# A change to a kernel

A Trainium2 kernel in Tile. Each change is traced through the code before it is run; then its result is given, and at the end why.

## The inputs

From the reference program:

~~~python
D_MODEL = 1024
BATCH = 1
SEQ = 256
DEPTH = 1
HEAD_DIM = 64
SWA_Q_HEADS = 8
SWA_KV_HEADS = 2
SWA_GROUP = SWA_Q_HEADS // SWA_KV_HEADS
WINDOW = 128
FOX_HEADS = 8
Q_BLOCK = 128
N_EXPERTS = 32
TOP_K = 4
D_FF = D_MODEL
SWIGLU_LIMIT = 7.0
SWIGLU_ALPHA = 1.702
EXPERT_BLOCK = 256
LN_EPS = 1e-5
DEEPNORM_ALPHA = (2.0 * DEPTH) ** 0.25
DEEPNORM_BETA = (8.0 * DEPTH) ** -0.25
SWA_Q_W = SWA_Q_HEADS * HEAD_DIM
SWA_KV_W = SWA_KV_HEADS * HEAD_DIM
FOX_W = FOX_HEADS * HEAD_DIM
IN_SPLITS = (SWA_Q_W, SWA_KV_W, SWA_KV_W, FOX_W, FOX_W, FOX_W, FOX_HEADS, D_MODEL, D_MODEL)
IN_WIDTH = sum(IN_SPLITS)
kernel_name = 'hybrid_swa_sink_fox_moe_deepnorm'
_drawn_inputs = setup_inputs
def setup_inputs(seed: int = 0) -> dict:
    key = jax.random.key(seed)
    ks = jax.random.split(key, 20)
    beta = DEEPNORM_BETA
    def dense(k, shape, fan_in, scale=1.0):
        return jax.random.normal(k, shape, jnp.float32) * (scale * fan_in ** -0.5)
    kin = jax.random.split(ks[0], len(IN_SPLITS))
    in_scales = (1.0, 1.0, beta, 1.0, 1.0, beta, 1.0, 1.0, 1.0)
    w_in = jnp.concatenate([dense(kin[i], (DEPTH, D_MODEL, w), D_MODEL, in_scales[i]) for i, w in enumerate(IN_SPLITS)], axis=-1)
    return {
        'x': jax.random.normal(ks[1], (BATCH, SEQ, D_MODEL), jnp.float32),
        'w_in': w_in,
        'b_forget': 2.0 + 4.0 * jax.random.uniform(ks[2], (DEPTH, FOX_HEADS), jnp.float32),
        'sink': 0.5 * jax.random.normal(ks[3], (DEPTH, SWA_KV_HEADS, SWA_GROUP), jnp.float32),
        'w_proj_swa': dense(ks[4], (DEPTH, SWA_Q_W, D_MODEL), SWA_Q_W, beta),
        'w_proj_fox': dense(ks[5], (DEPTH, FOX_W, D_MODEL), FOX_W, beta),
        'w_out': dense(ks[6], (DEPTH, D_MODEL, D_MODEL), D_MODEL, beta),
        'ln1_g': 1.0 + 0.02 * jax.random.normal(ks[7], (DEPTH, D_MODEL), jnp.float32),
        'ln1_b': 0.02 * jax.random.normal(ks[8], (DEPTH, D_MODEL), jnp.float32),
        'w_router': dense(ks[9], (DEPTH, D_MODEL, N_EXPERTS), D_MODEL),
        'b_router': 0.01 * jax.random.normal(ks[10], (DEPTH, N_EXPERTS), jnp.float32),
        'w_gate_up': dense(ks[11], (DEPTH, N_EXPERTS, D_MODEL, 2 * D_FF), D_MODEL, beta),
        'b_gate_up': 0.01 * jax.random.normal(ks[12], (DEPTH, N_EXPERTS, 2 * D_FF), jnp.float32),
        'w_down': dense(ks[13], (DEPTH, N_EXPERTS, D_FF, D_MODEL), D_FF, beta),
        'b_down': 0.01 * jax.random.normal(ks[14], (DEPTH, N_EXPERTS, D_MODEL), jnp.float32),
        'ln2_g': 1.0 + 0.02 * jax.random.normal(ks[15], (DEPTH, D_MODEL), jnp.float32),
        'ln2_b': 0.02 * jax.random.normal(ks[16], (DEPTH, D_MODEL), jnp.float32),
    }
def setup_inputs(seed=0):
    import zlib
    import numpy as np
    out = dict(_drawn_inputs(seed))
    spreads = {}
    factors = {'b_forget': 41.224,
     'sink': 24.195,
     'b_router': 6.54,
     'b_gate_up': 26.253,
     'b_down': 8.0,
     'ln2_g': 8.11,
     'ln2_b': 8.14}
    for name, (base, spread) in spreads.items():
        noise = np.random.default_rng([zlib.crc32(name.encode()), seed]).standard_normal(out[name].shape)
        drawn = base * np.exp(spread * noise) if base else spread * noise
        out[name] = __import__('jax').numpy.asarray(drawn.astype(out[name].dtype))
    for name, factor in factors.items():
        out[name] = (out[name] * factor).astype(out[name].dtype)
    return out
~~~

## The kernel

This version passes the check below. Parts that the changes do not touch are left out, as marked.

~~~python
import math
from contextlib import ExitStack
import numpy as np
import concourse.bass as bass
import concourse.tile as tile
from concourse import mybir
from concourse.bass import ds
F32 = mybir.dt.float32
F32R = mybir.dt.float32r
I32 = mybir.dt.int32
AF = mybir.ActivationFunctionType
OP = mybir.AluOpType
AX = mybir.AxisListType
ET = mybir.EngineType
PSUM = bass.MemoryType.PSUM
P = 128
D = 1024
T = 256
NE = 32
CAP = 64
NEXTRA = T // CAP - 1
NSLOT = 16
OVER = 12
REST = 10
SMALL = 20
EPS = 1e-5
ALPHA = 2.0 ** 0.25
BIG = 1.0e30
QA, KA, VA, QF, KF, VF, FL, GA, GF, WIN = 0, 512, 640, 768, 1280, 1792, 2304, 2312, 3336, 4360
def layer(tc, x, w_in, b_forget, sink, w_proj_swa, w_proj_fox, w_out, ln1_g, ln1_b, w_router, b_router,
# ... lines 31 to 33 left out
    w_gate_up, w_down = w_gate_up[0], w_down[0]
    pe, act, dve, pool, sp = nc.tensor, nc.scalar, nc.vector, nc.gpsimd, nc.sync
    def row_bcast(ap, n):
        return bass.AP(tensor=ap.tensor, offset=ap.offset, ap=[[0, P], [1, n]])
    with ExitStack() as ctx:
        per = ctx.enter_context(tc.tile_pool(name="per", bufs=1))
        slot_of = [4, 5, 1, 0, 7, 8, 2, 3, 9, 6]
        small = ExitStack()
        slots = {i: small.enter_context(tc.tile_pool(name=f"slot{i}", bufs=1, side="right")) for i in reversed(slot_of)}
        ctx.enter_context(tc.manual_schedule())
        def slot_tile(i, dt=F32):
            return slots[i].tile([P, 4096], dt, name="w", tag="w")
        h_perm = per.tile([P, 2, 8, P], F32, name="h_perm")
        ident = per.tile([P, P], F32, name="ident")
        bT = per.tile([P, 8, 2, NE], F32, name="bT")
        iota_s = per.tile([P, CAP], F32, name="iota_s")
        posm = per.tile([P, 2, NE], F32, name="posm")
        gate = per.tile([P, 2, NE], F32, name="gate")
        novf = per.tile([1, 1], I32, name="novf")
        oexp = per.tile([1, NSLOT], I32, name="oexp")
        ooff = per.tile([P, NSLOT], F32, name="ooff")
        cnt = per.tile([P, NE], F32, name="cnt")
        ones = per.tile([P, P], F32, name="ones")
        eps = per.tile([P, 1], F32, name="eps")
        gcol = per.tile([P, 2, 8], F32, name="gcol")
        warm = per.tile([P, 1], F32, name="warm")
        tri = per.tile([P, P], F32, name="tri")
        alpha_i = per.tile([P, P], F32, name="alpha_i")
        gb = per.tile([P, 2, D], F32, name="gb")
        top = per.tile([P, 2, 8], F32, name="top")
        mask = per.tile([P, 2, NE], F32, name="mask")
        sel = per.tile([P, 2, 4, NE], F32, name="sel")
        def carve(tl, state, shape):
            n = int(np.prod(shape))
            v = tl[:, state[0]:state[0] + n]
            state[0] += n
            assert state[0] <= 4096
            names = "abcd"[:len(shape)]
            if len(shape) > 1:
                v = v.rearrange("p (" + " ".join(names) + ") -> p " + " ".join(names),
                                **{k: s for k, s in zip(names, shape)})
            return v
        flip = [0]
        def evac(dst, src, scale=None):
            flip[0] ^= 1
            if flip[0]:
                act.activation(dst, src, AF.Copy, scale=1.0 if scale is None else scale)
            elif scale is None:
                dve.tensor_copy(dst, src)
            else:
                dve.tensor_scalar(dst, src, scale, None, op0=OP.mult)
        def table(func):
            act.activation(warm, eps, func)
        def split(hi, lo, src):
            act.activation(hi, src, AF.Copy)
            dve.tensor_tensor(lo, src, hi.bitcast(F32), op=OP.subtract)
        items = [("G", 0, q) for q in range(4)]
        for e in range(1, NE):
            items += [("G", e, q) for q in range(4)] + [("D", e - 1, q) for q in range(2)]
        items += [("D", NE - 1, q) for q in range(2)]
        where, nxt, big = {}, [0], []
        def fetch(kind, e, q, r, n=1):
            src, m = (w_gate_up, 2) if kind == "G" else (w_down, 4)
            src = src[e].rearrange("a (p c) n -> p (a c) n", c=8)[:, m * q:m * q + m * n, :]
            sp.dma_start(r.rearrange("p (c n) -> p c n", c=m * n), src)
        def fetch_last(k, r):
            src = w_down[NE - 1].rearrange("(p c) n -> p c n", c=8)[:, :, 512 * k:512 * k + 512]
            dst = r.rearrange("p (c n) -> p c n", c=8)
            cuts = (0, 2, 4, 6, 7, 8) if k else (0, 4, 6, 7, 8)
            for c0, c1 in zip(cuts, cuts[1:]):
                sp.dma_start(dst[:, c0:c1], src[:, c0:c1])
        def big_tile():
            return big[nxt[0] // 2 % 5].tile([P, 2 * 4096], F32, name="ww", tag="ww")
        def load_next(n=1):
            while n > 0 and nxt[0] < len(items):
                i = nxt[0]
                kind, e, q = items[i]
                if i < SMALL:
                    where[kind, e, q] = slot_tile(slot_of[i % 10])
                    fetch(kind, slice(e, e + 1), q, where[kind, e, q])
                    m = 1
                else:
                    if not big:
                        small.close()
                        for u in reversed(range(5)):
                            big.append(ctx.enter_context(tc.tile_pool(name=f"two{u}", bufs=1, side="right")))
                        big.reverse()
                    r = big_tile()
                    for a in range(2):
                        where[kind, e, q + a] = r[:, 4096 * a:4096 * a + 4096]
                    if i + 2 < len(items):
                        fetch(kind, slice(e, e + 1), q, r, 2)
                    else:
                        for k in range(2):
                            fetch_last(k, where[kind, e, k])
                    m = 2
                nxt[0] += m
                n -= m
# ... lines 132 to 146 left out
        with tc.tile_pool(name="hd", bufs=1) as hd:
            x_sb = hd.tile([P, 2, D], F32, name="x_sb")
            for t in range(2):
                sp.dma_start(x_sb[:, t], x[t * P:(t + 1) * P])
            wr = hd.tile([P, 8, NE], F32, name="wr")
            brt = hd.tile([P, NE], F32, name="brt")
            lnr = hd.tile([16, P], F32, name="lnr")
            SUBS = [[(KA, 128)], [(VA, 128), (FL, 8)], [(QA, 128), (QA + 256, 128)], [(QA + 128, 128), (QA + 384, 128)]]
# ... lines 155 to 157 left out
            def load_in(i):
                r = waits[i % 3 if i < 12 else i % 2]
                n = sum(m for _, m in SUBS[i])
                raws[i] = []
                o = 0
                for n0, m in SUBS[i]:
                    dst = r[:, 8 * o:8 * (o + m)].rearrange("p (c n) -> p c n", n=m)
                    sp.dma_start(dst, w_in_v[:, :, n0:n0 + m])
                    raws[i].append(dst)
                    o += m
            p2_ctx = ExitStack()
            with ExitStack() as at_ctx:
                at_pool = ExitStack()
                at = at_pool.enter_context(tc.tile_pool(name="at", bufs=1))
                pjp = at_ctx.enter_context(tc.tile_pool(name="pj", bufs=2, space=PSUM))
                scp = at_ctx.enter_context(tc.tile_pool(name="sc", bufs=3, space=PSUM))
                tpp = at_ctx.enter_context(tc.tile_pool(name="tp", bufs=3, space=PSUM))
# ... lines 175 to 184 left out
                bfb = at.tile([P, 8], F32, name="bfb")
                sp.dma_start(bfb, row_bcast(b_forget, 8))
                snk = at.tile([P, 8], F32, name="snk")
                sp.dma_start(snk, row_bcast(sink, 8))
                dve.tensor_scalar(tri, jp, 0.0, None, op0=OP.is_ge)
                neg1 = at.tile([P, P], F32R, name="neg1")
                act.activation(neg1, ones, AF.Copy, scale=-1.0)
                odd = at.tile([P, 2], F32, name="odd")
# ... lines 193 to 195 left out
                v = at.tile([P, 2, 640], F32, name="v")
                cau = at.tile([P, 2, P], F32, name="cau")
                swa = at.tile([P, 3, P], F32, name="swa")
# ... lines 199 to 208 left out
                LF = at.tile([P, 2, 2, P], F32, name="S", bufs=2)
                pool.memset(LF, 0.0)
                x_v = x_sb.rearrange("p t (i c) -> p t c i", c=8)
                def turn_x(t, c0):
                    pt = (tpp if t else pjp).tile([P, 4, P], F32, name="tp" if t else "pj")
                    for c in range(4):
                        pe.transpose(pt[:, c, :], x_v[:, t, c0 + c, :], ident)
                    cs = slice(c0, c0 + 4)
                    split(xh[:, cs, t * P:(t + 1) * P], xl[:, cs, t * P:(t + 1) * P], pt)
# ... lines 218 to 238 left out
                def projT(i, dst, scale=None):
                    hi, lo = hls[i]
                    n = hi.shape[2] // P
                    pt = pjp.tile([P, 2, T], F32, name="pj")
                    for j in range(n):
                        cs = slice(j * P, (j + 1) * P)
                        for c in range(8):
                            pe.matmul(pt[:, j, :], hi[:, c, cs], xh[:, c, :], start=c == 0, stop=False)
                            pe.matmul(pt[:, j, :], hi[:, c, cs], xl[:, c, :], start=False, stop=False)
                            pe.matmul(pt[:, j, :], lo[:, c, cs], xh[:, c, :], start=False, stop=c == 7)
                    evac(dst, pt if n > 1 else pt[:, 0], scale)
                def projN(i, dst):
                    hi, lo = hls[i]
                    n = hi.shape[2]
                    pt = pjp.tile([P, 2, 256], F32, name="pj")
                    for t in range(2):
                        ts = slice(t * P, (t + 1) * P)
                        for c in range(8):
                            pe.matmul(pt[:, t, :n], xh[:, c, ts], hi[:, c, :], start=c == 0 and t == 0, stop=False)
                            pe.matmul(pt[:, t, :n], xh[:, c, ts], lo[:, c, :], start=False, stop=False)
                            pe.matmul(pt[:, t, :n], xl[:, c, ts], hi[:, c, :], start=False, stop=c == 7 and t == 1)
                    for d, c0, c1 in dst:
                        evac(d, pt[:, :, c0:c1])
                fl = at.tile([P, 2, 8], F32, name="fl")
# ... lines 263 to 273 left out
                lf = at.tile([P, 2, 8], F32, name="lf")
                z, az, e1, u1, ln_u, d1, m1 = [at.tile([P, 2, 8], F32, name=f"lf{i}") for i in range(7)]
# ... lines 276 to 291 left out
                cum = at.tile([P, 2, 384], F32R, name="cum")
                cq = at.tile([P, 2, 8], F32, name="cq")
                def cums():
                    pt = tpp.tile([P, 2, T], F32, name="tp")
# ... lines 296 to 299 left out
                    hi = at.tile([P, 2, T], F32R, name="S", bufs=2)
                    act.activation(hi, pt, AF.Copy)
                    even = hi.bitcast(F32)
                    lo = at.tile([P, 2, T], F32, name="PT")
# ... lines 304 to 308 left out
                    pq = tpp.tile([P, 2, 8], F32, name="tp")
# ... lines 310 to 317 left out
                nsnk = at.tile([P, 8], F32, name="nsnk")
                dve.tensor_scalar(nsnk, snk, -1.0, None, op0=OP.mult)
                st, PTs = {}, {}
                PTb.append(at.tile([P, 2, 384], F32, name="PT"))
                def scores(i):
# ... lines 323 to 325 left out
                    sc = [scp.tile([P, 384], F32, name="sc") for _ in range(2)]
# ... lines 327 to 336 left out
                    S = at.tile([P, 2, 384], F32, name="S", bufs=2)
                    mx = at.tile([P, 2, 2], F32, name="mx", bufs=2)
                    sm = at.tile([P, 2, 2], F32, name="sm", bufs=2)
# ... lines 340 to 359 left out
                    if not fox:
                        es = at.tile([P, 2, 2], F32, name="es", bufs=2)
# ... lines 362 to 370 left out
                def transposes(i):
                    S, PT = st[i], PTb[i % 2]
                    for s in range(2):
                        pt = tpp.tile([P, 384], F32, name="tp")
                        for b in range(3):
                            pe.transpose(pt[:, b * P:(b + 1) * P], S[:, s, b * P:(b + 1) * P], ident)
                        act.activation(PT[:, s], pt, AF.Copy)
                    PTs[i] = PT
                def pv(i):
                    fox, j = divmod(i, 4)
                    PT = PTs[i]
                    yt = tpp.tile([P, T], F32, name="tp")
                    for b, (o0, o1, c0) in enumerate(((0, 256, 0), (128, 256, 256))):
                        for s in range(2):
                            vc = 128 + 64 * (2 * j + s) if fox else 64 * s
                            pe.matmul(yt[64 * s:64 * s + 64, o0:o1], v[:, b, vc:vc + 64],
                                      PT[:, s, c0:c0 + o1 - o0], start=b == 0, stop=b == 1)
                    split(yh[:, fox, j], yl[:, fox, j], yt)
                hl, more2 = {}, []
                def split_u(u):
# ... lines 391 to 400 left out
                    else:
                        w_r = p2.tile([P, 2, 512], F32R, name="w_r", bufs=5)
# ... lines 403 to 406 left out
                for i in range(10):
# ... lines 408 to 419 left out
                    if i == 0:
                        pt = tpp.tile([P, 8, 2 * NE], F32, name="tp")
# ... lines 422 to 444 left out
                    if i == 8:
                        at_pool.close()
                        p2 = p2_ctx.enter_context(tc.tile_pool(name="p2", bufs=1))
# ... lines 448 to 455 left out
            xp = ctx.enter_context(tc.tile_pool(name="xp", bufs=2, space=PSUM))
            gp = ctx.enter_context(tc.tile_pool(name="gp", bufs=2, space=PSUM))
            accp = ctx.enter_context(tc.tile_pool(name="acc", bufs=1, space=PSUM))
            def acc_tiles():
                return [[accp.tile([P, 512], F32, name=f"acc{t}{k}") for k in range(2)] for t in range(2)]
            wb = hd.tile([P, 8, NE], F32, name="wb")
            gnat = hd.tile([P, 2, 8], F32, name="gnat")
            sums = hd.tile([P, 2, NE], F32, name="sums")
            lower = acc_tiles()
            banks = {(0, n0): lower[n0 // 2][n0 % 2] for n0 in range(4)}
            for i in range(2):
                banks[1, i] = gp.tile([P, 512], F32, name="G")
                banks[1, 2 + i] = xp.tile([P, 512], F32, name="X")
            def mix_lo(n0):
                ns = slice(2 * n0, 2 * n0 + 2)
                dve.tensor_tensor(xl[:, ns], raw_f[:, ns], xh[:, ns].bitcast(F32), op=OP.subtract)
# ... lines 472 to 498 left out
            mv = hd.tile([P, 2, 2], F32, name="mv")
            stt = [hd.tile([P, 2, 6], F32, name=f"stt{t}") for t in range(2)]
            rs = hd.tile([P, 2], F32, name="rs")
            nm = hd.tile([P, 2], F32, name="nm")
            OH0 = hd.tile([P, 2, 2, CAP], F32, name="OH0")
            tix = hd.tile([P, 2, 8], mybir.dt.uint32, name="tix")
            iota_e = hd.tile([P, NE], F32, name="iota_e")
            lgN = hd.tile([P, 2, NE], F32, name="lgN")
            shf = hd.tile([P, 2, NE], F32, name="shf")
            pool.iota(iota_e, pattern=[[1, NE]], base=0, channel_multiplier=0, allow_small_or_imprecise_dtypes=True)
            def out_proj(c, t, k):
                ts = slice(t * P, (t + 1) * P)
                hi, lo = hl[16 + 2 * c + k]
                for a, w in ((xh, hi), (xh, lo), (xl, hi)):
                    pe.matmul(po[t][k], a[:, c, ts], w, start=c == 0 and a is xh and w is hi, stop=c == 7 and a is xl)
            def residual(t, k):
                ks = slice(512 * k, 512 * k + 512)
                dve.scalar_tensor_tensor(r[:, t, ks], r[:, t, ks], ALPHA, po[t][k], op0=OP.mult, op1=OP.add)
                dve.bn_stats(stt[t][:, k], r[:, t, ks])
                if k:
                    dve.bn_aggr(mv[:, t], stt[t])
                    act.activation(rs[:, t:t + 1], mv[:, t, 1:2], AF.Sqrt, bias=eps)
            def shift(t):
                dve.reciprocal(rs[:, t:t + 1], rs[:, t:t + 1])
                dve.scalar_tensor_tensor(nm[:, t:t + 1], mv[:, t, 0:1], -1.0, rs[:, t:t + 1], op0=OP.mult, op1=OP.mult)
                dve.scalar_tensor_tensor(shf[:, t], sums[:, 0], nm[:, t:t + 1], sums[:, 1], op0=OP.mult, op1=OP.add)
            def normed(t):
                for k in range(2):
                    act.activation(h_perm[:, t].rearrange("p c i -> p i c")[:, 64 * k:64 * k + 64],
                                   r[:, t, 512 * k:512 * k + 512].rearrange("p (i c) -> p i c", c=8),
                                   AF.Identity, bias=nm[:, t:t + 1], scale=rs[:, t:t + 1])
            hT = {}
            def turn(t, k, eng):
                pt = gp.tile([P, 4, P], F32, name="G")
                for c in range(4):
                    pe.transpose(pt[:, c, :], r[:, t, (4 * k + c) * P:(4 * k + c + 1) * P], ident)
                hT[t, k] = p2.tile([P, 4, P], F32, name="hT", bufs=2)
                if eng is act:
                    act.activation(hT[t, k], pt, AF.Copy)
                else:
                    dve.tensor_copy(hT[t, k], pt)
            lg = {}
            def logits(t, k):
                if k == 0:
                    lg[t] = accp.tile([P, NE], F32, name="acc00")
                for c in range(4):
                    pe.matmul(lg[t], hT[t, k][:, c, :], wr[:, 4 * k + c, :], start=k + c == 0, stop=k == 1 and c == 3)
            def choice(t):
                dve.scalar_tensor_tensor(lgN[:, t], lg[t], rs[:, t:t + 1], shf[:, t], op0=OP.mult, op1=OP.add)
                dve.max(top[:, t], lgN[:, t])
                dve.max_index(tix[:, t], top[:, t], lgN[:, t])
                shp = [P, 4, NE]
                dve.tensor_tensor(sel[:, t], iota_e[:, None, :].to_broadcast(shp),
                                  tix[:, t, :4, None].to_broadcast(shp), op=OP.is_equal)
                dve.tensor_reduce(mask[:, t], sel[:, t].rearrange("p k e -> p e k"), axis=AX.X, op=OP.add)
            def positions(t):
                pt = accp.tile([P, NE], F32, name="acc01")
                if t:
                    pe.matmul(pt, ones, mask[:, 0], start=True, stop=False)
                pe.matmul(pt, tri, mask[:, t], start=not t, stop=True)
                dve.tensor_mul(posm[:, t], pt, mask[:, t])
                dve.tensor_tensor(OH0[:, t], iota_s[:, None, :].to_broadcast([P, 2, CAP]),
                                  posm[:, t, 0:2, None].to_broadcast([P, 2, CAP]), op=OP.is_equal)
            def gather0(t, h):
                for c in range(4):
                    pe.matmul(pg[h][:, c, :], h_perm[:, t, 4 * h + c, :], OH0[:, t].rearrange("p a s -> p (a s)"),
                              start=t == 0 and c == 0, stop=t == 1 and c == 3)
            for c in range(4):
# ... lines 567 to 570 left out
                if c == 0:
                    pt = gp.tile([P, 16], F32, name="G")
# ... lines 573 to 578 left out
                if c == 2:
                    pt = gp.tile([P, 2 * NE], F32, name="G")
# ... lines 581 to 608 left out
            pg = [xp.tile([P, 4, 2 * CAP], F32, name="X") for _ in range(2)]
# ... lines 610 to 624 left out
        with tc.tile_pool(name="mo", bufs=1) as mo:
            b_dn = mo.tile([NE, D], F32, name="rows")
            act.dma_start(b_dn, b_down[0])
            mo.tile([P, 8, P], F32, name="G_sb")
            for _ in range(2):
                mo.tile([P, 4, 2, CAP], F32, name="tb", bufs=2)
            xTs, GTs, aTs, Ds = {}, {}, {}, {}
            NB = NEXTRA * NE
            lst = mo.tile([P, 2, NSLOT], F32, name="lst")
            def overflow_list():
                w = mo.tile([P, 5, NB], F32, name="aT", bufs=2)
                incl, ovf, hit, num = w[:, 0], w[:, 1], w[:, 2], w[:, 3:5]
                nth = mo.tile([P, 1], F32, name="nth")
                found = mo.tile([P, 2], F32, name="found")
# ... lines 639 to 653 left out
            def overflow_offsets():
                pt = xp.tile([P, 2, NSLOT], F32, name="X")
                pe.matmul(pt, ones, lst, start=True, stop=True)
                dve.tensor_copy(oexp, pt[0:1, 0])
                act.activation(ooff, pt[:, 1], AF.Copy)
            def onehot(g):
                OH = mo.tile([P, 2, 2, CAP], F32, name="OH")
                shp = [P, 2, 2, CAP]
                dve.tensor_tensor(OH, iota_s[:, None, None, :].to_broadcast(shp),
                                  posm[:, :, 2 * g:2 * g + 2, None].to_broadcast(shp), op=OP.is_equal)
                return OH
            def gather(g, OH, c0):
                if c0 == 0:
                    xTs[g] = mo.tile([P, 8, 2, CAP], F32, name="xTe", bufs=2)
                pt = xp.tile([P, 4, 2 * CAP], F32, name="X")
                for c in range(4):
                    for t in range(2):
                        pe.matmul(pt[:, c, :], h_perm[:, t, c0 + c, :], OH[:, t].rearrange("p a s -> p (a s)"),
                                  start=t == 0, stop=t == 1)
                dve.tensor_copy(xTs[g][:, c0:c0 + 4].rearrange("p c a s -> p c (a s)"), pt)
            def weighted(pos, gcol):
                OHg = mo.tile([P, 2, 2, CAP], F32, name="OHg")
                for t in range(2):
                    dve.tensor_scalar(OHg[:, t], iota_s[:, None, :].to_broadcast([P, 2, CAP]), pos[:, t],
                                      gcol[:, t], op0=OP.is_equal, op1=OP.mult)
                return OHg
            def paired(e):
                OHg = mo.tile([P, 2, 2, CAP], F32, name="OHg")
                for i in range(2):
                    for t in range(2):
                        dve.tensor_scalar(OHg[:, t, i], iota_s, posm[:, t, e + i:e + i + 1], gate[:, t, e + i:e + i + 1],
                                          op0=OP.is_equal, op1=OP.mult)
                return OHg
            def scatter(OHg):
                GT = mo.tile([P, T], F32, name="GT", bufs=2)
                pt = xp.tile([P, T], F32, name="X")
                for t in range(2):
                    pe.transpose(pt[:, t * P:(t + 1) * P], OHg[:, t].rearrange("p k s -> p (k s)"), ident)
                act.activation(GT, pt, AF.Copy)
                return GT
            def up_proj(xT_e, weights):
                G = [gp.tile([P, 512], F32, name="G") for _ in range(2)]
                for c in range(8):
                    if c % 2 == 0:
                        w = weights("G", c // 2).rearrange("p (c n) -> p c n", c=2)
                    for hf in range(2):
                        for k in range(2):
                            n0 = k * 1024 + hf * 512
                            pe.matmul(G[hf][64 * k:64 * k + 64, :], xT_e[:, c, :], w[:, c % 2, n0:n0 + 512],
                                      start=c == 0, stop=c == 7)
                G_sb = mo.tile([P, 8, P], F32, name="G_sb")
                for hf in range(2):
                    dst = G_sb.rearrange("q c p -> q p c")[:, 64 * hf:64 * hf + 64]
                    src = G[hf].rearrange("q (p c) -> q p c", c=8)
                    if hf:
                        dve.tensor_copy(dst, src)
                    else:
                        act.activation(dst, src, AF.Copy)
                return G_sb
            def swiglu(G_sb, bias):
                aT = mo.tile([P, 8, CAP], F32, name="aT", bufs=2)
                for c0 in (0, 4):
                    pt = xp.tile([P, 4, 2, CAP], F32, name="X")
                    for c in range(4):
                        pe.transpose(pt[:, c].rearrange("p k s -> p (k s)"), G_sb[:, c0 + c, :], ident)
                    tb = mo.tile([P, 4, 2, CAP], F32, name="tb", bufs=2)
                    sg = mo.tile([P, 4, CAP], F32, name="sg", bufs=2)
                    dve.tensor_tensor(tb, pt, bias[:, c0:c0 + 4, :, None].to_broadcast([P, 4, 2, CAP]), op=OP.add)
                    dve.tensor_scalar(tb, tb, 7.0, None, op0=OP.min)
                    act.activation(sg, tb[:, :, 0, :], AF.Sigmoid, scale=1.702)
                    dve.tensor_scalar(tb[:, :, 1, :], tb[:, :, 1, :], -7.0, 1.0, op0=OP.max, op1=OP.add)
                    dve.tensor_mul(tb[:, :, 1, :], tb[:, :, 1, :], tb[:, :, 0, :])
                    dve.tensor_mul(aT[:, c0:c0 + 4], tb[:, :, 1, :], sg)
                return aT
            def down(aT, weights):
                pt = xp.tile([P, 512], F32, name="X")
                for c in range(8):
                    if c % 4 == 0:
                        w = weights("D", c // 4).rearrange("p (c n) -> p c n", c=4)
                    for k in range(2):
                        pe.matmul(pt[64 * k:64 * k + 64, :], aT[:, c, :], w[:, c % 4, k * 512:(k + 1) * 512],
                                  start=c == 0, stop=c == 7)
                return pt
            def halves(pt):
                D_sb = mo.tile([P, 512], F32, name="D_sb")
                act.activation(D_sb[:, :256], pt[:, :256], AF.Copy)
                dve.tensor_copy(D_sb[:, 256:], pt[:, 256:])
                return D_sb
            def stacked(dst, pt):
                n = dst.shape[1] // 2
                act.activation(dst[:, :n], pt[0][:64, :n], AF.Copy)
                dve.tensor_copy(dst[:, n:], pt[1][64:, :n])
            def combine(GT, D_sb, first=False):
                for t in range(2):
                    for k in range(2):
                        r = slice(64 * k, 64 * k + 64)
                        pe.matmul(acc[t][k], GT[r, t * P:(t + 1) * P], D_sb[r, :], start=first, stop=False)
            def overflow():
                w2 = big_tile()
                ws = [w2[:, 4096 * i:4096 * i + 4096] for i in range(2)]
                with tc.For_i(0, n_ov, 1) as i:
                    e = nc.values_load(oexp[0:1, ds(i, 1)], engines=(ET.SP, ET.DVE), min_val=0, max_val=NE - 1)
                    def weights(kind, q):
                        fetch(kind, ds(e, 1), q, ws[q % 2])
                        return ws[q % 2]
                    pos = mo.tile([P, 2, 1], F32, name="opos")
                    gcol = mo.tile([P, 2, 1], F32, name="ogate")
                    bcol = mo.tile([P, 8, 2], F32, name="obias")
                    dve.tensor_tensor(pos, posm[:, :, ds(e, 1)], ooff[:, None, ds(i, 1)].to_broadcast([P, 2, 1]),
                                      op=OP.subtract)
                    dve.tensor_copy(gcol, gate[:, :, ds(e, 1)])
                    dve.tensor_copy(bcol[:, :, :, None], bT[:, :, :, ds(e, 1)])
                    OH = mo.tile([P, 2, CAP], F32, name="sg", bufs=2)
                    xT_e = mo.tile([P, 8, P], F32, name="G_sb")[:, :, :CAP]
                    for t in range(2):
                        dve.tensor_scalar(OH[:, t], iota_s, pos[:, t], None, op0=OP.is_equal)
                    pt = xp.tile([P, 8, CAP], F32, name="X")
                    for c in range(8):
                        for t in range(2):
                            pe.matmul(pt[:, c, :], h_perm[:, t, c, :], OH[:, t], start=t == 0, stop=t == 1)
                    dve.tensor_copy(xT_e, pt)
                    aT = swiglu(up_proj(xT_e, weights), bcol)
                    GT = scatter(weighted(pos, gcol))
                    combine(GT, halves(down(aT, weights)))
            def ln2_rows(rows):
                for a in range(2):
                    for k in range(2):
                        cs = slice(512 * k, 512 * k + 512)
                        pt = xp.tile([P, 512], F32, name="X")
                        pe.matmul(pt, ones[NE * a:NE * a + 1, :], rows[NE * a:NE * a + 1, cs], start=True, stop=True)
                        act.activation(gb[:, a, cs], pt, AF.Copy)
            xTs[0] = mo.tile([P, 8, 2, CAP], F32, name="xTe", bufs=2)
            for c in range(8):
                dst, src = xTs[0][:, c].rearrange("p a s -> p (a s)"), pg[c // 4][:, c % 4]
                if c < 4:
                    dve.tensor_scalar(dst, src, gcol[:, 0, c:c + 1], gcol[:, 1, c:c + 1], op0=OP.mult, op1=OP.add)
                else:
                    act.activation(dst, src, AF.Identity, scale=gcol[:, 0, c:c + 1], bias=gcol[:, 1, c:c + 1])
            gx = mo.tile([P, 2, 4], F32, name="gx")
            gs = mo.tile([P, 2], F32, name="gs")
            for t in range(2):
                dve.tensor_scalar(gx[:, t], top[:, t, :4], top[:, t, 0:1], None, op0=OP.subtract)
                act.activation(gx[:, t], gx[:, t], AF.Exp, accum_out=gs[:, t:t + 1])
            table(AF.Sigmoid)
            dve.reciprocal(gs, gs)
            for t in range(2):
                dve.tensor_scalar(gx[:, t], gx[:, t], gs[:, t:t + 1], None, op0=OP.mult)
                dve.tensor_mul(sel[:, t], sel[:, t], gx[:, t, :, None].to_broadcast([P, 4, NE]))
                dve.tensor_reduce(gate[:, t], sel[:, t].rearrange("p k e -> p e k"), axis=AX.X, op=OP.add)
            for a, op in ((0, OP.mult), (1, OP.add)):
                for t in range(2):
                    dve.tensor_tensor(h_perm[:, t], h_perm[:, t], gb[:, a].rearrange("p (i c) -> p c i", c=8), op=op)
            last = NE - 1
            hv = h_perm.rearrange("p t c i -> p t i c")
            for e in range(NE):
                g = e // 2
                if e < last - 1:
                    OHg = weighted(posm[:, :, e:e + 1], gate[:, :, e:e + 1])
                if e % 2 == 0 and e + 2 <= last:
                    OH = onehot(g + 1)
                if e == last - 1:
                    GTs[e] = scatter(paired(e))
                G_sb = up_proj(xTs[g][:, :, e % 2, :], lambda kind, q: where[kind, e, q])
                load_next({2: 0, 3: 10, OVER: 2}.get(e, 4))
                if e > 1 and e != OVER + 1:
                    combine(GTs[e - 2], Ds[e - 2], e == 2)
                if e == REST + 1:
                    ln2_rows(rows)
                if e == REST:
                    pt = xp.tile([P, T], F32, name="X")
                    for t in range(2):
                        pe.transpose(pt[:NE, t * P:(t + 1) * P], gate[:, t], ident)
                    gateT = mo.tile([NE, T], F32, name="sg", bufs=2)
                    act.activation(gateT, pt[:NE], AF.Copy)
                    for t in range(2):
                        for k in range(2):
                            pe.matmul(acc[t][k], alpha_i, hv[:, t, 64 * k:64 * k + 64, :], start=False, stop=False)
                    for t in range(2):
                        for k in range(2):
                            pe.matmul(acc[t][k], gateT[:, t * P:(t + 1) * P], b_dn[:, k * 512:(k + 1) * 512],
                                      start=False, stop=False)
                    rows = mo.tile([NE + 1, D], F32, name="rows")
                    act.dma_start(rows[0:1], ln2_g)
                    act.dma_start(rows[NE:], ln2_b)
                if e < last - 1:
                    GTs[e] = scatter(OHg)
                if 2 * (g + 1) <= last:
                    gather(g + 1, OH, 4 * (e % 2))
                if e == last - 1:
                    pair = mo.tile([P, D], F32, name="rows")
                aTs[e] = swiglu(G_sb, bT[:, :, :, e])
                if e == last:
                    table(AF.Sqrt)
                if e:
                    pt = down(aTs[e - 1], lambda kind, q: where[kind, e - 1, q])
                    load_next(0 if e == 2 else 2)
                    if e < last:
                        Ds[e - 1] = halves(pt)
                    else:
                        stacked(pair[:64], [pt, pt])
                if e == 0:
                    pt = xp.tile([P, NE], F32, name="X")
                    for t in range(2):
                        pe.matmul(pt, ones, mask[:, t], start=t == 0, stop=t == 1)
                    act.activation(cnt, pt, AF.Copy)
                    overflow_list()
                if e == OVER:
                    overflow_offsets()
                    combine(GTs[e - 1], Ds[e - 1])
                    n_ov = nc.values_load(novf, min_val=0, max_val=NSLOT - 1)
                    with tc.If(n_ov > 0):
# ... lines 865 to 867 left out
            mv = mo.tile([P, 2, 2], F32, name="mv2")
            rs = mo.tile([P, 2], F32, name="rs2")
            nm = mo.tile([P, 1], F32, name="nm2")
            stt = mo.tile([P, 2, 2, 6], F32, name="stt2")
            cs = [slice(512 * k, 512 * k + 512) for k in range(2)]
            def stats(t, k):
                dve.bn_stats(stt[:, t, k], acc[t][k])
                if k == 1:
                    dve.bn_aggr(mv[:, t], stt[:, t])
                    act.activation(rs[:, t:t + 1], mv[:, t, 1:2], AF.Sqrt, bias=eps)
            def half_down(k, pt, c0, c1):
                w = where["D", last, k].rearrange("p (c n) -> p c n", c=8)
                for c in range(c0, c1):
                    for j in range(2):
                        pe.matmul(pt[j][64 * j:64 * j + 64, :256], aTs[last][:, c, :], w[:, c, 256 * j:256 * j + 256],
                                  start=c == 0, stop=c == 7)
                if c1 == 8:
                    stacked(pair[64:, 512 * k:512 * k + 512], pt)
            def pair_combine(k):
                for t in range(2):
                    pe.matmul(acc[t][k], GTs[last - 1][:, t * P:(t + 1) * P], pair[:, 512 * k:512 * k + 512],
                              start=False, stop=True)
            half_down(0, [gp.tile([P, 512], F32, name="G") for _ in range(2)], 0, 8)
            pt = [xp.tile([P, 512], F32, name="X") for _ in range(2)]
            half_down(1, pt, 0, 2)
            pair_combine(0)
            stats(0, 0)
            stats(1, 0)
            half_down(1, pt, 2, 8)
            pair_combine(1)
            def scaled(t, k):
                dve.scalar_tensor_tensor(y[:, t, cs[k]], acc[t][k], mv[:, t, 0:1], gb[:, 0, cs[k]],
                                         op0=OP.subtract, op1=OP.mult)
            def shifted(t, k):
                dve.scalar_tensor_tensor(y[:, t, cs[k]], y[:, t, cs[k]], rs[:, t:t + 1], gb[:, 1, cs[k]],
                                         op0=OP.mult, op1=OP.add)
                sp.dma_start(out[t * P:(t + 1) * P, cs[k]], y[:, t, cs[k]])
            stats(0, 1)
            stats(1, 1)
            dve.reciprocal(rs[:, 0:1], rs[:, 0:1])
            dve.scalar_tensor_tensor(nm, mv[:, 0, 0:1], -1.0, rs[:, 0:1], op0=OP.mult, op1=OP.mult)
            act.activation(y[:, 0, cs[1]], acc[0][1], AF.Identity, bias=nm, scale=rs[:, 0:1])
            for a, op in ((0, OP.mult), (1, OP.add)):
                pool.tensor_tensor(y[:, 0, cs[1]], y[:, 0, cs[1]], gb[:, a, cs[1]], op=op)
            scaled(0, 0)
            dve.reciprocal(rs[:, 1:2], rs[:, 1:2])
            shifted(0, 0)
            for k in range(2):
                scaled(1, k)
                shifted(1, k)
            act.dma_start(out[0:P, cs[1]], y[:, 0, cs[1]])
_INS = ['x', 'w_in', 'b_forget', 'sink', 'w_proj_swa', 'w_proj_fox', 'w_out', 'ln1_g', 'ln1_b', 'w_router', 'b_router',
        'w_gate_up', 'b_gate_up', 'w_down', 'b_down', 'ln2_g', 'ln2_b']
_OUTS = [((1, T, D), 'float32')]
def kernel(**inputs):
# ... lines 923 to 926 left out
    from concourse.bass_utils import run_bass_kernel_spmd as _run
    nc = _bacc.Bacc("TRN2", target_bir_lowering=False, num_devices=1, dynamic_dma_scratch_size=1024)
    arrays, args = {}, []
    for name in _INS:
        a = _np.ascontiguousarray(inputs[name])
        arrays[f"in_{name}_dram"] = a
        args.append(nc.dram_tensor(f"in_{name}_dram", a.shape, _mybir.dt.from_np(a.dtype), kind="ExternalInput").ap())
    for i, (shape, dtype) in enumerate(_OUTS):
        dt = _mybir.dt.from_np(_np.dtype(dtype))
        args.append(nc.dram_tensor(f"out_{i}_dram", shape, dt, kind="ExternalOutput").ap())
# ... lines 937 to 941 left out
~~~

## The check

Each version is built for the chip and then run in the instruction-level simulator with its race detector on. The run must end, and the outputs must be finite and agree with the reference within bounds. A version can fail by a data race, a semaphore race, a deadlock, NaN or inf, wrong values, a read of memory that it has not written, or a refusal by the build. The simulator fills memory that was never written with NaN and refuses most reads of bytes that still belong to an earlier tile. Tile gives a tile its slot at its first write; tiles of one tag take their slots in the order in which the code first writes them, while other ready work may be reordered; a deadlock over slots is found when the kernel is built.

## Change 1, to the kernel above

~~~diff
--- before.py
+++ after.py
@@ -88,20 +88,22 @@
             act.activation(hi, src, AF.Copy)
             dve.tensor_tensor(lo, src, hi.bitcast(F32), op=OP.subtract)
         items = [("G", 0, q) for q in range(4)]
-        for e in range(1, NE):
+        for e in range(1, NE - 1):
             items += [("G", e, q) for q in range(4)] + [("D", e - 1, q) for q in range(2)]
-        items += [("D", NE - 1, q) for q in range(2)]
+        items += [("D", NE - 2, q) for q in range(2)] + [(k, NE - 1, q) for k, n in (("G", 4), ("D", 2)) for q in range(n)]
         where, nxt, big = {}, [0], []
         def fetch(kind, e, q, r, n=1):
             src, m = (w_gate_up, 2) if kind == "G" else (w_down, 4)
             src = src[e].rearrange("a (p c) n -> p (a c) n", c=8)[:, m * q:m * q + m * n, :]
             sp.dma_start(r.rearrange("p (c n) -> p c n", c=m * n), src)
-        def fetch_last(k, r):
-            src = w_down[NE - 1].rearrange("(p c) n -> p c n", c=8)[:, :, 512 * k:512 * k + 512]
-            dst = r.rearrange("p (c n) -> p c n", c=8)
-            cuts = (0, 2, 4, 6, 7, 8) if k else (0, 4, 6, 7, 8)
-            for c0, c1 in zip(cuts, cuts[1:]):
-                sp.dma_start(dst[:, c0:c1], src[:, c0:c1])
+        def fetch_last(r):
+            src, dst = w_down[NE - 1].rearrange("(p c) n -> p c n", c=8), r.rearrange("p (c n) -> p c n", c=8)
+            for c0 in (0, 2, 4):
+                sp.dma_start(dst[:, c0:c0 + 2], src[:, c0:c0 + 2])
+            src, dst = [a.rearrange("p c (k h n) -> p c k h n", k=2, h=2) for a in (src, dst)]
+            for h, c0, c1 in ((0, 6, 8), (1, 6, 7), (1, 7, 8)):
+                for c in range(c0, c1):
+                    sp.dma_start(dst[:, c, :, h], src[:, c, :, h])
         def big_tile():
             return big[nxt[0] // 2 % 5].tile([P, 2 * 4096], F32, name="ww", tag="ww")
         def load_next(n=1):
@@ -119,13 +121,13 @@
                             big.append(ctx.enter_context(tc.tile_pool(name=f"two{u}", bufs=1, side="right")))
                         big.reverse()
                     r = big_tile()
+                    where[kind, e] = r
                     for a in range(2):
                         where[kind, e, q + a] = r[:, 4096 * a:4096 * a + 4096]
                     if i + 2 < len(items):
                         fetch(kind, slice(e, e + 1), q, r, 2)
                     else:
-                        for k in range(2):
-                            fetch_last(k, where[kind, e, k])
+                        fetch_last(r)
                     m = 2
                 nxt[0] += m
                 n -= m
@@ -677,13 +679,6 @@
                     dve.tensor_scalar(OHg[:, t], iota_s[:, None, :].to_broadcast([P, 2, CAP]), pos[:, t],
                                       gcol[:, t], op0=OP.is_equal, op1=OP.mult)
                 return OHg
-            def paired(e):
-                OHg = mo.tile([P, 2, 2, CAP], F32, name="OHg")
-                for i in range(2):
-                    for t in range(2):
-                        dve.tensor_scalar(OHg[:, t, i], iota_s, posm[:, t, e + i:e + i + 1], gate[:, t, e + i:e + i + 1],
-                                          op0=OP.is_equal, op1=OP.mult)
-                return OHg
             def scatter(OHg):
                 GT = mo.tile([P, T], F32, name="GT", bufs=2)
                 pt = xp.tile([P, T], F32, name="X")
@@ -739,15 +734,14 @@
                 act.activation(D_sb[:, :256], pt[:, :256], AF.Copy)
                 dve.tensor_copy(D_sb[:, 256:], pt[:, 256:])
                 return D_sb
-            def stacked(dst, pt):
-                n = dst.shape[1] // 2
-                act.activation(dst[:, :n], pt[0][:64, :n], AF.Copy)
-                dve.tensor_copy(dst[:, n:], pt[1][64:, :n])
             def combine(GT, D_sb, first=False):
                 for t in range(2):
-                    for k in range(2):
+                    for k, h in ((0, 0), (1, 1), (0, 1), (1, 0)):
                         r = slice(64 * k, 64 * k + 64)
-                        pe.matmul(acc[t][k], GT[r, t * P:(t + 1) * P], D_sb[r, :], start=first, stop=False)
+                        pe.matmul(acc[t][h][:, 256 * k:256 * k + 256], GT[r, t * P:(t + 1) * P],
+                                  D_sb[r, 256 * h:256 * h + 256], start=first and k == h, stop=False)
+            def quarters(ap, h):
+                return ap.rearrange("p (k h n) -> p k h n", k=2, h=2)[:, :, h]
             def overflow():
                 w2 = big_tile()
                 ws = [w2[:, 4096 * i:4096 * i + 4096] for i in range(2)]
@@ -804,18 +798,15 @@
                 for t in range(2):
                     dve.tensor_tensor(h_perm[:, t], h_perm[:, t], gb[:, a].rearrange("p (i c) -> p c i", c=8), op=op)
             last = NE - 1
-            hv = h_perm.rearrange("p t c i -> p t i c")
+            hv = h_perm.rearrange("p t c (k h i) -> p t k h i c", k=2, h=2)
             for e in range(NE):
                 g = e // 2
-                if e < last - 1:
-                    OHg = weighted(posm[:, :, e:e + 1], gate[:, :, e:e + 1])
+                OHg = weighted(posm[:, :, e:e + 1], gate[:, :, e:e + 1])
                 if e % 2 == 0 and e + 2 <= last:
                     OH = onehot(g + 1)
-                if e == last - 1:
-                    GTs[e] = scatter(paired(e))
                 G_sb = up_proj(xTs[g][:, :, e % 2, :], lambda kind, q: where[kind, e, q])
                 load_next({2: 0, 3: 10, OVER: 2}.get(e, 4))
-                if e > 1 and e != OVER + 1:
+                if 1 < e < last and e != OVER + 1:
                     combine(GTs[e - 2], Ds[e - 2], e == 2)
                 if e == REST + 1:
                     ln2_rows(rows)
@@ -827,30 +818,28 @@
                     act.activation(gateT, pt[:NE], AF.Copy)
                     for t in range(2):
                         for k in range(2):
-                            pe.matmul(acc[t][k], alpha_i, hv[:, t, 64 * k:64 * k + 64, :], start=False, stop=False)
+                            pe.matmul(acc[t][k], alpha_i, hv[:, t, :, k], start=False, stop=False)
                     for t in range(2):
                         for k in range(2):
-                            pe.matmul(acc[t][k], gateT[:, t * P:(t + 1) * P], b_dn[:, k * 512:(k + 1) * 512],
+                            pe.matmul(acc[t][k], gateT[:, t * P:(t + 1) * P], quarters(b_dn, k),
                                       start=False, stop=False)
                     rows = mo.tile([NE + 1, D], F32, name="rows")
                     act.dma_start(rows[0:1], ln2_g)
                     act.dma_start(rows[NE:], ln2_b)
-                if e < last - 1:
-                    GTs[e] = scatter(OHg)
+                GTs[e] = scatter(OHg)
                 if 2 * (g + 1) <= last:
                     gather(g + 1, OH, 4 * (e % 2))
-                if e == last - 1:
-                    pair = mo.tile([P, D], F32, name="rows")
                 aTs[e] = swiglu(G_sb, bT[:, :, :, e])
                 if e == last:
                     table(AF.Sqrt)
-                if e:
+                if 0 < e < last:
                     pt = down(aTs[e - 1], lambda kind, q: where[kind, e - 1, q])
                     load_next(0 if e == 2 else 2)
-                    if e < last:
-                        Ds[e - 1] = halves(pt)
-                    else:
-                        stacked(pair[:64], [pt, pt])
+                    Ds[e - 1] = halves(pt)
+                if e == last - 1:
+                    pt = down(aTs[e], lambda kind, q: where[kind, e, q])
+                    combine(GTs[e - 1], Ds[e - 1])
+                    combine(GTs[e], halves(pt))
                 if e == 0:
                     pt = xp.tile([P, NE], F32, name="X")
                     for t in range(2):
@@ -869,53 +858,56 @@
             rs = mo.tile([P, 2], F32, name="rs2")
             nm = mo.tile([P, 1], F32, name="nm2")
             stt = mo.tile([P, 2, 2, 6], F32, name="stt2")
-            cs = [slice(512 * k, 512 * k + 512) for k in range(2)]
-            def stats(t, k):
-                dve.bn_stats(stt[:, t, k], acc[t][k])
-                if k == 1:
+            def stats(t, h):
+                dve.bn_stats(stt[:, t, h], acc[t][h])
+                if h == 1:
                     dve.bn_aggr(mv[:, t], stt[:, t])
                     act.activation(rs[:, t:t + 1], mv[:, t, 1:2], AF.Sqrt, bias=eps)
-            def half_down(k, pt, c0, c1):
-                w = where["D", last, k].rearrange("p (c n) -> p c n", c=8)
+            wv = where["D", last].rearrange("p (c k h n) -> p c k h n", c=8, k=2, h=2)
+            pt = [xp.tile([P, 256], F32, name="X") for _ in range(2)]
+            D_sb = mo.tile([P, 2, 256], F32, name="D_sb")
+            def last_down(h, c0, c1):
                 for c in range(c0, c1):
-                    for j in range(2):
-                        pe.matmul(pt[j][64 * j:64 * j + 64, :256], aTs[last][:, c, :], w[:, c, 256 * j:256 * j + 256],
-                                  start=c == 0, stop=c == 7)
-                if c1 == 8:
-                    stacked(pair[64:, 512 * k:512 * k + 512], pt)
-            def pair_combine(k):
+                    for k in range(2):
+                        pe.matmul(pt[h][64 * k:64 * k + 64], aTs[last][:, c, :], wv[:, c, k, h], start=c == 0, stop=c == 7)
+            def last_combine(h):
+                act.activation(D_sb[:, h, :128], pt[h][:, :128], AF.Copy)
+                dve.tensor_copy(D_sb[:, h, 128:], pt[h][:, 128:])
+                for t, k in ((0, 0), (1, 1), (0, 1), (1, 0)):
+                    r = slice(64 * k, 64 * k + 64)
+                    pe.matmul(acc[t][h][:, 256 * k:256 * k + 256], GTs[last][r, t * P:(t + 1) * P], D_sb[r, h],
+                              start=False, stop=k != t)
                 for t in range(2):
-                    pe.matmul(acc[t][k], GTs[last - 1][:, t * P:(t + 1) * P], pair[:, 512 * k:512 * k + 512],
-                              start=False, stop=True)
-            half_down(0, [gp.tile([P, 512], F32, name="G") for _ in range(2)], 0, 8)
-            pt = [xp.tile([P, 512], F32, name="X") for _ in range(2)]
-            half_down(1, pt, 0, 2)
-            pair_combine(0)
-            stats(0, 0)
-            stats(1, 0)
-            half_down(1, pt, 2, 8)
-            pair_combine(1)
-            def scaled(t, k):
-                dve.scalar_tensor_tensor(y[:, t, cs[k]], acc[t][k], mv[:, t, 0:1], gb[:, 0, cs[k]],
-                                         op0=OP.subtract, op1=OP.mult)
-            def shifted(t, k):
-                dve.scalar_tensor_tensor(y[:, t, cs[k]], y[:, t, cs[k]], rs[:, t:t + 1], gb[:, 1, cs[k]],
-                                         op0=OP.mult, op1=OP.add)
-                sp.dma_start(out[t * P:(t + 1) * P, cs[k]], y[:, t, cs[k]])
-            stats(0, 1)
-            stats(1, 1)
+                    stats(t, h)
+            for c in (0, 2, 4):
+                for h in range(2):
+                    last_down(h, c, c + 2)
+            last_down(0, 6, 8)
+            last_combine(0)
+            last_down(1, 6, 8)
+            last_combine(1)
+            yv = [[quarters(y[:, t], h) for h in range(2)] for t in range(2)]
+            gv, bv = [[quarters(gb[:, a], h) for h in range(2)] for a in range(2)]
+            av = [[acc[t][h].rearrange("p (k n) -> p k n", k=2) for h in range(2)] for t in range(2)]
+            def store(t, h, eng):
+                eng.dma_start(quarters(out[t * P:(t + 1) * P], h), yv[t][h])
+            def scaled(t, h):
+                dve.scalar_tensor_tensor(yv[t][h], av[t][h], mv[:, t, 0:1], gv[h], op0=OP.subtract, op1=OP.mult)
+            def shifted(t, h):
+                dve.scalar_tensor_tensor(yv[t][h], yv[t][h], rs[:, t:t + 1], bv[h], op0=OP.mult, op1=OP.add)
+                store(t, h, sp)
             dve.reciprocal(rs[:, 0:1], rs[:, 0:1])
             dve.scalar_tensor_tensor(nm, mv[:, 0, 0:1], -1.0, rs[:, 0:1], op0=OP.mult, op1=OP.mult)
-            act.activation(y[:, 0, cs[1]], acc[0][1], AF.Identity, bias=nm, scale=rs[:, 0:1])
-            for a, op in ((0, OP.mult), (1, OP.add)):
-                pool.tensor_tensor(y[:, 0, cs[1]], y[:, 0, cs[1]], gb[:, a, cs[1]], op=op)
+            act.activation(yv[0][1], av[0][1], AF.Identity, bias=nm, scale=rs[:, 0:1])
+            for a, op in ((gv, OP.mult), (bv, OP.add)):
+                pool.tensor_tensor(yv[0][1], yv[0][1], a[1], op=op)
             scaled(0, 0)
             dve.reciprocal(rs[:, 1:2], rs[:, 1:2])
             shifted(0, 0)
-            for k in range(2):
-                scaled(1, k)
-                shifted(1, k)
-            act.dma_start(out[0:P, cs[1]], y[:, 0, cs[1]])
+            for h in range(2):
+                scaled(1, h)
+                shifted(1, h)
+            store(0, 1, act)
 _INS = ['x', 'w_in', 'b_forget', 'sink', 'w_proj_swa', 'w_proj_fox', 'w_out', 'ln1_g', 'ln1_b', 'w_router', 'b_router',
         'w_gate_up', 'b_gate_up', 'w_down', 'b_down', 'ln2_g', 'ln2_b']
 _OUTS = [((1, T, D), 'float32')]
~~~

### Trace

1. The diff, hunk by hunk.
- `items`: D(30) now comes before G(31); the length stays 192.
- `fetch_last(r)`: one whole `ww` tile, laid out `p c n` with n=1024, in seven DMAs.
- `load_next`: adds `where[kind, e] = r` and calls `fetch_last(r)` once.
- `paired` and `stacked` are removed, and with them the `pair` tile of tag `rows`.
- `combine`: four matmuls per t into column halves of `acc[t][h]`, from row groups 0:64 and 64:128; new start flag; `quarters` is added.
- Expert loop: new `hv` view; `weighted` and `scatter` for every e; at e=30 a second `down` and two `combine` calls; `quarters(b_dn, k)`. Tags GT, D_sb, X, OHg, aT.
- Tail: `last_down`, `last_combine`, X tiles [P,256], D_sb [P,2,256], quarter views of y, gb, out.

2. Layout of acc. `down` puts output columns 512k..512k+512 on partitions 64k..64k+64. `D_sb[r, 256h:256h+256]` is therefore global columns 512k+256h+n, and lands in `acc[t][h][:, 256k+n]`. `quarters(ap,h)` selects "(k h n)" at h, the same columns in the same order. `hv[:, t, :, k]` runs over (k, i, c) with i<32: h_perm index 64k+32h+i, global column 8(64k+32h+i)+c = 512k+256h+8i+c. All three writers agree, and so do `yv`, `gv`, `bv` and `store`. `bn_stats` is indifferent to column order.

3. Start flags at e=2. Do two groups in one bank clear each other? Order (k,h): (0,0) start, (1,1) start, (0,1) no start, (1,0) no start. The Trainium skill, "PSUM — Partial Sum Buffer", states that a first matmul clears the bits of the whole bank on the quadrants written, and that a later matmul without the flag overwrites where bits are clear. Each output covers 128 partitions. Bank h=0: (0,0) clears it and writes columns 0:256, then (1,0) overwrites 256:512. Bank h=1 is the mirror. One start per bank, so the sums are right. `stop=k != t` marks the second write of each `acc[t][h]` in `last_combine`.

4. Item indices. Expert e's block (1≤e≤30) starts at 4+6(e-1): G30 is 178..181, D29 is 182,183, D30 is 184,185, G31 is 186..189, D31 is 190,191. All starts are even, so pairs never straddle a kind, and `i + 2 < len(items)` is false only at 190. Big pool = i//2 % 5: G30 takes 4 and 0, D29 1, D30 2, G31 3 and 4, D31 0.

5. How far ahead is the fetch? The prologue count lies in lines left out. From the loop: e=0 loads 4, e=1 loads 6, e=2 none, e=3 loads 12, the others up to e=29 load 6; `big_tile()` in `overflow` borrows the next slot. With ten slots and a prologue of p items, the count after e=3 is p+22, and after e=29 it is p+22+156 = p+178. With p=10 that is 188 on entering e=30: D29 and D30 are present. 186,187 went into pool 3 at the end of e=29, last held by items 176,177 (D28, read at e=29); after up_proj(30), `load_next(4)` fetches 188..191 into pools 4 and 0, last held by 178..181 (G30, just read). After down(29), `load_next(2)` finds no item left. D30 in pool 2 is untouched when `down(aTs[30])` reads it. The old order needed 184..187 at e=31 only, the new one needs 185 at e=30; p=10 fits ten slots and the regular need of G(e) on entry (e=30 needs 182 ≤ p+178). No missing key, no slot cycle, subject to p being 10.

6. `fetch_last` coverage. c=0..5 are loaded whole; (0,6,8) loads h=0 of c=6,7; (1,6,7) and (1,7,8) load h=1. Every (c,k,h) read by `wv[:, c, k, h]` is written, with runs of 256 contiguous elements. `where["D", last]` is set at i=190.

7. Tag GT, bufs=2. At e=30: `combine(GTs[28])` is traced before `scatter` writes GTs[30] into that slot. GTs[29] and GTs[30] are both read later in e=30. At e=31 GTs[31] takes GTs[29]'s slot, whose reader was traced earlier. Each of experts 28..31 is combined once.

8. Tag D_sb, one slot. At e=30: Ds[28] is read at the top; `Ds[29] = halves(pt)`; second `down`; `combine(GTs[29], Ds[29])`; then `halves(pt)` is evaluated for the last combine. The reader of Ds[29] precedes the new write. The tail tile is 2·256·4 = 2 KiB, the same size, written after combine(30). Tag aT: aTs[29] and aTs[30] are both consumed in e=30, before aTs[31].

9. Tag X, two slots. In e=30 each tile is evacuated before the one two later is written. In the tail pt[0] and pt[1] hold both slots, one bank each; partitions 0:64 and 64:128 are different quadrants, each with its own start at c=0. The ACT and DVE copies out of one bank are two engines on one tile, which Tile serializes. `pg` and `gp` no longer matter here.

10. Do two row tiles write one bank? In the old `combine`, `acc[t][0]` took rows 0:64 only and `acc[t][1]` rows 64:128 only, apart from full-height matmuls; the old tail kept separate tiles `pt[j]` and used the full 128-row `pair_combine`. Now `acc[t][h]` is written by `GT[0:64]` and by `GT[64:128]`, since k selects the row group and h the bank. For t=0 the queue is: bank acc00 rows 0:64, acc01 rows 64:128, acc01 rows 0:64, acc00 rows 64:128. The second and third are neighbours on PE, use different row tiles, and write the same bank on all four quadrants (columns 256:512 and 0:256). The Trainium skill, "TensorE: Matmul & The Clock Gate", states that matmuls in distinct row groups run concurrently, a few ns apart; starting and ending in program order does not keep them from overlapping. The PSUM page cited in step 3 says different row tiles may not access one bank at once, that software must synchronize them, and that disjoint columns do not help. Tile gives two TensorE instructions queue order only. No line of `combine` puts a wait or dependency between them. Both operands of all four matmuls, `GT` and `D_sb`, are ready before the first, so nothing else spaces them. The conflict stands.

11. First occurrence: `combine(GTs[0], Ds[0], True)` at e=2, and every combine after. In `last_combine` the order (0,0),(1,1),(0,1),(1,0) gives acc[0][h] rows 0:64, acc[1][h] rows 64:128, acc[0][h] rows 64:128, acc[1][h] rows 0:64: again two row tiles per bank, one instruction apart, with no semaphore.

12. Operand legality. Moving operands have 512 elements at most; `hv[:, t, :, k]` has three free dims, `quarters(b_dn, k)` two. Stationary and moving operands share start partition 64k. `pool.tensor_tensor` touches SBUF only. `y` is defined in lines left out. SBUF use does not grow.

13. Weighing. Layout, flags, fetch order and slot rotation close. The one fault is the unsynchronized pair of PE writes from different row tiles into one acc bank, present on every schedule from e=2. A build check on it would come earlier, but the printed lines show none. The forecast is a PSUM bank conflict reported as a data race in `combine`.

Verdict before the run: it fails with a data race (chance of passing: 27 in 100).

### Result

The version failed with a data race.

~~~text
PsumBankConflict: PSUM bank conflict (core 0): PE WRITE(acc01_2200) and the earlier PE WRITE(acc01_2200) both use PSUM bank 5, partitions 0-31, and nothing orders them: the earlier instruction is PE instruction #1486 and engine PE is only synchronized with PE instructions through #1452. PSUM collision: two Tensor Engine matmuls from different row tiles (stationary operands at SBUF partitions 64 and 0, tiling mode 64x128) write the same PSUM bank quadrant (partitions 0-127 and 0-127) without ordering. The PE array runs different row tiles of one tiling mode concurrently; on trn2 this is NRT error 1004 (PSUM_COLLISION) at 4 or more fp32 columns per matmul and silently wrong sums at 1-2 columns.
Prior Instruction I-2510 :  PE Matmult wait:S[DVE_49]>=324 out=[dt.float32@acc01_2200_set+256:[[512, 128], [1, 256]]] in=[dt.float32@D_sb_2464_set+33024:[[512, 64], [1, 256]], dt.float32@GT_2291_set+16384:[[256, 64], [1, 128]]] start_tensor_calc=True stop_tensor_calc=False tile_size=(64, 128) tile_position=(64, 0) 
Current Instruction I-2511 :  PE Matmult out=[dt.float32@acc01_2200_set:[[512, 128], [1, 256]]] in=[dt.float32@D_sb_2464_set+256:[[512, 64], [1, 256]], dt.float32@GT_2291_set:[[256, 64], [1, 128]]] start_tensor_calc=False stop_tensor_calc=False tile_size=(64, 128) tile_position=(0, 0) 
~~~

## Trying a fix

Step 10 already found this fault, and step 11 its twin in `last_combine`. In the message, I-2510 reads SBUF partitions 64 on and writes columns 256:512 of `acc01`; I-2511 reads partitions 0 on and writes columns 0:256. Both hit bank 5 in mode 64x128, with PE synchronized only through #1452. Each bank needs full-height matmuls.

~~~diff
--- before.py
+++ after.py
@@ -731,14 +731,12 @@
                 return pt
             def halves(pt):
-                D_sb = mo.tile([P, 512], F32, name="D_sb")
-                act.activation(D_sb[:, :256], pt[:, :256], AF.Copy)
-                dve.tensor_copy(D_sb[:, 256:], pt[:, 256:])
-                return D_sb
+                src = pt.rearrange("p (h n) -> p h n", h=2)
+                act.activation(diag[:64, :, 0], src[:64], AF.Copy)
+                dve.tensor_copy(diag[64:, :, 1], src[64:])
+                return blocks
             def combine(GT, D_sb, first=False):
                 for t in range(2):
-                    for k, h in ((0, 0), (1, 1), (0, 1), (1, 0)):
-                        r = slice(64 * k, 64 * k + 64)
-                        pe.matmul(acc[t][h][:, 256 * k:256 * k + 256], GT[r, t * P:(t + 1) * P],
-                                  D_sb[r, 256 * h:256 * h + 256], start=first and k == h, stop=False)
+                    for h in range(2):
+                        pe.matmul(acc[t][h], GT[:, t * P:(t + 1) * P], D_sb[:, h], start=first, stop=False)
             def quarters(ap, h):
                 return ap.rearrange("p (k h n) -> p k h n", k=2, h=2)[:, :, h]
@@ -799,4 +797,7 @@
                     dve.tensor_tensor(h_perm[:, t], h_perm[:, t], gb[:, a].rearrange("p (i c) -> p c i", c=8), op=op)
             last = NE - 1
+            blocks = mo.tile([P, 2, 512], F32, name="D_sb")
+            pool.memset(blocks, 0.0)
+            diag = blocks.rearrange("p h (k n) -> p h k n", k=2)
             hv = h_perm.rearrange("p t c (k h i) -> p t k h i c", k=2, h=2)
             for e in range(NE):
@@ -866,5 +867,4 @@
             wv = where["D", last].rearrange("p (c k h n) -> p c k h n", c=8, k=2, h=2)
             pt = [xp.tile([P, 256], F32, name="X") for _ in range(2)]
-            D_sb = mo.tile([P, 2, 256], F32, name="D_sb")
             def last_down(h, c0, c1):
                 for c in range(c0, c1):
@@ -872,10 +872,8 @@
                         pe.matmul(pt[h][64 * k:64 * k + 64], aTs[last][:, c, :], wv[:, c, k, h], start=c == 0, stop=c == 7)
             def last_combine(h):
-                act.activation(D_sb[:, h, :128], pt[h][:, :128], AF.Copy)
-                dve.tensor_copy(D_sb[:, h, 128:], pt[h][:, 128:])
-                for t, k in ((0, 0), (1, 1), (0, 1), (1, 0)):
-                    r = slice(64 * k, 64 * k + 64)
-                    pe.matmul(acc[t][h][:, 256 * k:256 * k + 256], GTs[last][r, t * P:(t + 1) * P], D_sb[r, h],
-                              start=False, stop=k != t)
+                act.activation(diag[:64, h, 0], pt[h][:64], AF.Copy)
+                dve.tensor_copy(diag[64:, h, 1], pt[h][64:])
+                for t in range(2):
+                    pe.matmul(acc[t][h], GTs[last][:, t * P:(t + 1) * P], blocks[:, h], start=False, stop=True)
                 for t in range(2):
                     stats(t, h)
~~~

Each `acc[t][h]` now gets one 128-row matmul of 512 columns; zeros off the diagonal keep both halves apart, so the sums are unchanged and no 64-row tiles remain. `D_sb` grows from 2 to 4 KiB per partition, and left-out allocations could make that too much. The reused tile keeps program order: each combine is traced before the next copy. Operand shapes and a hidden fault in the new tail are smaller risks. Chance of passing: 77 in 100.

The patched version passed the check.

The run confirms that the build accepts the patch, including the larger `D_sb`, and that the check passes; the patched version was not run on a chip. The patch cures the fault and keeps the column layout. It gives up the overlap of two row tiles in `combine` and 2 KiB per partition. "Each bank needs full-height matmuls" is false: separate banks or a real wait would also do. The `last_combine` hunk was not tested alone.

## Why change 1 failed

The rule comes from the Trainium skill, "PSUM — Partial Sum Buffer": row tiles of one tiling mode may not write one bank quadrant at once unless software synchronizes them. With 256 columns per matmul a chip would raise error 1004 (not run on a chip). Before the change `k` picked both bank and row tile in `combine`, so the two row tiles always wrote different banks.

The trace in hindsight. Step 10 decided it, naming the reported pair; step 11 placed it at e=2. Two details of step 10 are false. "Ready before the first": I-2510, the second matmul, carries `wait:S[DVE_49]>=324`, likely for `D_sb[:, 256:]`; it is the third that has no wait. "Apart from full-height matmuls": the `gateT` matmul into `acc[t][k]` has 32 rows, not 128.

Step 5 rested on a guessed prologue of 10 in left-out lines; its sum p+178 recounts, and the build accepted the failing version with that item order, so it found no missing key and no slot deadlock. The patched version keeps that order and passed. Step 13's doubt is settled: the build accepted the kernel. Step 11's tail conflict was not reached in the failing run.

To carry over. When a change re-maps which PSUM bank or columns a matmul writes whose stationary operand has at most 64 rows (a row tile), list the bank and row tile of each matmul in PE order. Two row tiles of one tiling mode writing one bank quadrant with nothing ordering them conflict, even on disjoint columns; separate banks, a real wait or an explicit drain, or one full-height matmul in their place would each do.
